# A change to a kernel

A Trainium2 kernel in raw Bass for eight cores. Each change is traced through the code before it is run; then its result is given, and at the end why.

## The inputs

From the reference program:

~~~python
D_MODEL = 2048
BATCH = 4
SEQ = 2048
DEPTH = 1
CHUNK = 64
N_PAST_CHUNKS = 8
BAND = (N_PAST_CHUNKS + 1) * CHUNK
ATTN_WIDTH = D_MODEL // 2
ATTN_HEAD_DIM = 64
ATTN_HEADS = ATTN_WIDTH // ATTN_HEAD_DIM
MAX_REL = 4 * CHUNK
REC_WIDTH = D_MODEL - ATTN_WIDTH
REC_HEAD_DIM = 128
REC_HEADS = REC_WIDTH // REC_HEAD_DIM
MIX_WIDTH = ATTN_WIDTH + REC_WIDTH
IN_PROJ_WIDTH = 3 * ATTN_WIDTH + 4 * REC_WIDTH
D_FF = ((8 * D_MODEL // 3 + 255) // 256) * 256
ALPHA = (2 * DEPTH) ** 0.25
BETA = (8 * DEPTH) ** -0.25
EPS = 1e-5
N_MOD = 6
def setup_inputs(seed: int = 0) -> dict:
    key = jax.random.key(seed)
    ks = jax.random.split(key, 20)
    f32 = jnp.float32
    nrm = lambda k, shape, s: jax.random.normal(k, shape, f32) * s
    return {
        "x": nrm(ks[0], (BATCH, SEQ, D_MODEL), 1.0),
        "c": nrm(ks[1], (BATCH, D_MODEL), 1.0),
        "w_ada": nrm(ks[2], (DEPTH, D_MODEL, N_MOD * D_MODEL), 0.5 * D_MODEL ** -0.5),
        "b_ada": nrm(ks[3], (DEPTH, N_MOD * D_MODEL), 0.01),
        "w_in": nrm(ks[4], (DEPTH, D_MODEL, IN_PROJ_WIDTH), D_MODEL ** -0.5),
        "rel_bias": nrm(ks[5], (DEPTH, ATTN_HEADS, 2 * MAX_REL + 1), 0.1),
        "attn_norm_g": 1.0 + nrm(ks[6], (DEPTH, ATTN_WIDTH), 0.02),
        "lb_logits": nrm(ks[7], (DEPTH + 1, REC_WIDTH), 0.1),
        "gnorm_g": 1.0 + nrm(ks[8], (DEPTH, REC_HEAD_DIM), 0.02),
        "w_o": nrm(ks[9], (DEPTH, MIX_WIDTH, D_MODEL), BETA * MIX_WIDTH ** -0.5),
        "ln1_g": 1.0 + nrm(ks[10], (DEPTH, D_MODEL), 0.02),
        "ln1_b": nrm(ks[11], (DEPTH, D_MODEL), 0.01),
        "w_ffn_in": nrm(ks[12], (DEPTH, D_MODEL, 2 * D_FF), D_MODEL ** -0.5),
        "w_ffn_out": nrm(ks[13], (DEPTH, D_FF, D_MODEL), BETA * D_FF ** -0.5),
        "ln2_g": 1.0 + nrm(ks[14], (DEPTH, D_MODEL), 0.02),
        "ln2_b": nrm(ks[15], (DEPTH, D_MODEL), 0.01),
    }
~~~

## The kernel

This version passes the check below. Parts that the changes do not touch are left out, as marked.

~~~python
import numpy as np
import concourse.bass as bass
import concourse.mybir as mybir
from concourse.bass_utils import run_bass_kernel_spmd
F32 = mybir.dt.float32
BF16 = mybir.dt.bfloat16
AF = mybir.ActivationFunctionType
ALU = mybir.AluOpType
AX = mybir.AxisListType
D = 2048
SEQ = 2048
NB = 4
# ... lines 13 to 18 left out
KB = 1024
class Sig:
# ... lines 21 to 25 left out
    def inc(self, ins, *event, by=1):
        ins.then_inc(self.h, by)
        self.n += by
        self.table[(self.name,) + event] = self.n
    def at(self, *event):
        if self.table["final"]:
            return self.table[(self.name,) + event]
        return 1
# ... lines 34 to 58 left out
    for ga in range(4):
# ... lines 60 to 67 left out
    bank, before, last, i = {}, {}, {}, 0
# ... lines 69 to 72 left out
        before[name] = last.get(b)
# ... lines 74 to 93 left out
def emit_program(table):
# ... lines 95 to 106 left out
    biasd = dt("biastab", [16, 128, 640], F32, kind="ExternalInput").ap()
# ... lines 108 to 119 left out
    RING, CONST, OT, HT, W = 0, 48 * KB, 67 * KB, 99 * KB, 163 * KB
    def sb(name, off, shape, dtype):
        return nc.alloc_sbuf_tensor_at("sb_" + name, shape, dtype, offset=BASE + off)
    con = [CONST]
    def const(name, shape, dtype):
        n = 2 if dtype == BF16 else 4
        for d_ in shape[1:]:
            n *= d_
        t = sb(name, con[0], shape, dtype)
        con[0] += (n + 31) // 32 * 32
        assert con[0] <= OT, con[0] - OT
        return t
    slot16 = [sb("slot%d" % i, RING + i * 16 * KB, [128, 16, 512], BF16) for i in range(3)]
    slot8 = [sb("half%d" % i, RING + i * 8 * KB, [128, 16, 256], BF16) for i in range(6)]
    ringE = [sb("ringE%d" % i, RING + i * 4 * KB, [128, 4, 512], BF16) for i in range(12)]
    ident_f = const("ident_f", [128, 128], F32)
    ident_b = const("ident_b", [128, 128], BF16)
    valid = const("valid", [128, NT], F32)
    modfm = const("modfm", [128, 96], F32)
    modT = const("modT", [128, 128], F32)
    epst = const("epst", [128, 1], F32)
    onec = const("onec", [128, 1], F32)
    lbt = const("lbt", [128, 8], F32)
    homl = const("homl", [128, 8], F32)
    lbh = const("lbh", [128, 8], F32)
    nq = const("nq", [128, 8], F32)
    c_f = const("c_f", [128, 16], F32)
    c_act = const("c_act", [128, 16], BF16)
    bada = const("bada", [128, 96], F32)
    lbl = const("lbl", [128, 16], F32)
    st6 = [const("st6_%d" % i, [128, 4, 6], F32) for i in range(8)]
    mvt = [const("mv_%d" % i, [128, 2], F32) for i in range(8)]
    sdt = [const("sd_%d" % i, [128, 1], F32) for i in range(8)]
    rst = [const("rs_%d" % i, [128, 1], F32) for i in range(8)]
    nmt = [const("nm_%d" % i, [128, 1], F32) for i in range(8)]
    smt = [const("smt_%d" % i, [128, 8], F32) for i in range(8)]
    nmx = const("nmx", [128, 2, 4], F32)
    ssum = const("ssum", [128, 2, 4], F32)
    oss = const("oss", [128, 4], F32)
    ott = const("ott", [128, 4], F32)
    oxx = const("oxx", [128, 4], F32)
    oln = const("oln", [128, 4], F32)
    ors = const("ors", [128, 4], F32)
    gex = const("gex", [128, 2], F32)
    dd = const("dd", [128, 2, 4], F32)
    G4 = [const("G4_%d" % i, [128, 2, 4], F32) for i in range(2)]
    e0 = [const("e0_%d" % i, [128, 2], F32) for i in range(2)]
    ssR = [const("ssR%d" % i, [128, 8], F32) for i in range(2)]
    lnR = const("lnR", [128, 8], F32)
    rsR = [const("rsR%d" % i, [128, 8], F32) for i in range(2)]
    junk = const("junk", [128, 2, 128], BF16)
    MIX = con[0]
    attn_t = const("attn_t", [128, 1024], F32)
    Sh = [const("Sh%d" % i, [128, 256], F32) for i in range(4)]
    V_ = sb("V_", MIX, [128, 256], F32)
    tmpS = sb("tmpS", MIX + KB, [128, 256], F32)
    Sbf = [sb("Sbf%d" % i, MIX + 2 * KB + i * 512, [128, 256], BF16) for i in range(2)]
    tok = [sb("tok%d" % i, MIX + 3 * KB + i * 512, [128, 256], BF16) for i in range(2)]
    cmask = const("cmask", [128, 128], F32)
    gng_t = const("gng_t", [128, 128], F32)
    atsb = [const("atsb%d" % i, [128, 256], BF16) for i in range(2)]
    onb2 = [const("onb2_%d" % i, [128, 256], BF16) for i in range(2)]
    mrow = const("mrow", [128, 512], BF16)
    big_r = const("big_r", [128, 128], F32)
    one_r = const("one_r", [128, 128], BF16)
    h2row = [sb("h2row%d" % i, MIX + i * 4 * KB, [128, 2048], BF16) for i in range(2)]
    jrow = sb("jrow", MIX + 8 * KB, [128, 2048], BF16)
    rb1 = sb("rb1", MIX, [128, 2048], F32)
    assert MIX + 12 * KB <= OT
    hT = [sb("hT%d" % i, HT + i * 16 * KB, [128, 16, 512], BF16) for i in range(4)]
    oT = sb("oT", OT, [128, 16, TOK], BF16)
    xb = [sb("xb%d" % i, OT + i * 8 * KB, [128, 2048], F32) for i in range(4)] + \
         [sb("xb%d" % (4 + i), HT + (32 + i * 8) * KB, [128, 2048], F32) for i in range(4)]
    xrow = {T: xb[T] for T in range(8)}
    xrow.update({8: xb[0], 9: xb[1], 10: xb[6], 11: xb[7], 12: xb[0], 13: xb[1], 14: xb[0], 15: xb[1]})
    S1bc = sb("S1bc", OT + 16 * KB, [128, 2048], F32)
    SH1bc = sb("SH1bc", OT + 24 * KB, [128, 2048], F32)
    hth = [sb("hth%d" % i, W + i * 4 * KB, [128, 2, 512], F32) for i in range(2)]
    hln = [sb("hln%d" % i, W + (8 + i * 4) * KB, [128, 2, 512], F32) for i in range(2)]
    hbb = [sb("hbb%d" % i, W + (16 + i * 4) * KB, [128, 2, 512], F32) for i in range(2)]
    hkh = [sb("hkh%d" % i, W + (24 + i * 2) * KB, [128, 2, 512], BF16) for i in range(2)]
    hkt = [sb("hkt%d" % i, W + (28 + i * 2) * KB, [128, 4, 256], BF16) for i in range(2)]
    hisb = [sb("hisb%d" % i, W + (32 + i * 4) * KB, [128, 8, 256], BF16) for i in range(2)]
    hrow = sb("hrow", W + 40 * KB, [128, 2048], BF16)
    ATT = [HT, W]
# ... lines 205 to 211 stand in the diff
    o_sb = sb("o_sb", W + 41 * KB, [128, 4, 64], F32)
    o_sq = sb("o_sq", W + 42 * KB, [128, 4, 64], F32)
    onb = [sb("onb%d" % i, W + 43 * KB + i * 512, [128, 256], BF16) for i in range(2)]
    isb = sb("isb", HT, [128, 8, 1024], BF16)
    th = sb("th", HT + 16 * KB, [128, 2, 512], F32)
    lnf = sb("lnf", HT + 20 * KB, [128, 2, 512], F32)
    bb = sb("bb", HT + 24 * KB, [128, 2, 512], F32)
    cc = sb("cc", HT + 28 * KB, [128, 2, 512], F32)
    gate = [sb("gate%d" % i, W + (8 + i * 4) * KB, [128, 4, 256], F32) for i in range(2)]
    sq = sb("sq", W + 16 * KB, [128, 2, 512], F32)
    ep = sb("ep", W + 20 * KB, [128, 2, 512], F32)
    nkT = [sb("nkT%d" % i, W + (24 + i * 2) * KB, [128, 2, 512], BF16) for i in range(2)]
    qtT = [sb("qtT%d" % i, W + (28 + i * 2) * KB, [128, 2, 512], BF16) for i in range(2)]
    t1 = [sb("t1_%d" % i, W + (32 + i * 4) * KB, [128, 4, 256], F32) for i in range(2)]
    x1all = sb("x1p", HT, [128, 8, 2048], F32)
    x1 = [x1all[:, (T + 4) % 8, :] for T in range(8)]
    g1bc = sb("g1bc", W, [128, 2048], F32)
    ln1g_t = sb("ln1g_t", W + 8 * KB, [128, 2048], F32)
    ln1b_t = sb("ln1b_t", W + 16 * KB, [128, 2048], F32)
    S2bc = sb("S2bc", W + 24 * KB, [128, 2048], F32)
    SH2bc = sb("SH2bc", W + 32 * KB, [128, 2048], F32)
    ztmp = [sb("ztmp%d" % i, W + 40 * KB + i * 2 * KB, [128, 512], F32) for i in range(2)]
    h2T = sb("h2T", OT, [128, 16, TOK], BF16)
    actall = sb("actT", HT, [128, 44, TOK], BF16)
    actT = [actall[:, (j + 16) % 44, :] for j in range(44)]
    sgb = [sb("sgb%d" % i, W + 40 * KB + i * 2 * KB, [128, 512], F32) for i in range(2)]
    adaX = sb("adaX", HT, [128, 16, 512], BF16)
    g2bc = sb("g2bc", W + 24 * KB, [128, 2048], F32)
    ln2g_t = sb("ln2g_t", OT, [128, 2048], F32)
    ln2b_t = sb("ln2b_t", OT + 8 * KB, [128, 2048], F32)
    zt = [sb("zt%d" % i, OT + 16 * KB + i * 2 * KB, [128, 512], F32) for i in range(8)]
    rb = [sb("rb0", W + 32 * KB, [128, 2048], F32), rb1]
    tmpy = sgb
    lowb = [nc.alloc_psum_tensor("pp_ps%d" % i, [128, 512], F32) for i in range(2)]
    S3 = nc.alloc_psum_tensor("pp_S", [128, 1536], F32)
    H3 = nc.alloc_psum_tensor("pp_H", [128, 1536], F32)
    ps = [lowb[0][:], lowb[1][:]] + [S3[:, i * 512:(i + 1) * 512] for i in range(3)] + [H3[:, i * 512:(i + 1) * 512] for i in range(3)]
    psb = [p.bitcast(BF16) for p in ps]
    psP = H3[:].bitcast(BF16)[:, 0:2048].rearrange("p (b c) -> p b c", b=2)[:, :, 0:640]
    def sig(name):
        return Sig(nc, name, table)
    consts = sig("consts")
    mconsts = sig("mconsts")
    w16_in = [sig("w16_in%d" % i) for i in range(3)]
    w8_in = [sig("w8_in%d" % i) for i in range(6)]
    ringE_in = [sig("ringE_in%d" % i) for i in range(12)]
    x_in = [sig("x_in%d" % i) for i in range(8)]
    adaX_in = sig("adaX_in")
    btab_in = [sig("btab_in%d" % i) for i in range(4)]
    mod_out = [sig("mod_out%d" % i) for i in range(3)]
    S1_in = sig("S1_in")
    SH1_in = sig("SH1_in")
    x1_in = [sig("x1_in%d" % i) for i in range(8)]
    ln1g_in = sig("ln1g_in")
    ln1b_in = sig("ln1b_in")
    ln2g_in = sig("ln2g_in")
    ln2b_in = sig("ln2b_in")
    g1_in = sig("g1_in")
    g2_in = sig("g2_in")
    S2_in = sig("S2_in")
    SH2_in = sig("SH2_in")
    x1_out = [sig("x1_out%d" % i) for i in range(8)]
    z_in = [sig("z_in%d" % i) for i in range(8)]
    z_out = [sig("z_out%d" % i) for i in range(8)]
    row_in = [sig("row_in%d" % i) for i in range(2)]
    o_out = [sig("o_out%d" % i) for i in range(2)]
    p_const = sig("p_const")
    pe_unit = sig("pe_unit")
    pe_tr = sig("pe_tr")
    pe_s = sig("pe_s")
    pe_pt = sig("pe_pt")
    pe_o = sig("pe_o")
    pe_at = sig("pe_at")
    pe_ds = sig("pe_ds")
    pe_w2 = sig("pe_w2")
    a_const = sig("a_const")
    a_ev = sig("a_ev")
    a_ln = sig("a_ln")
    a_rs = sig("a_rs")
    a_norm = sig("a_norm")
    a_h = sig("a_h")
    a_mod = sig("a_mod")
    a_exp = sig("a_exp")
    a_pt = sig("a_pt")
    a_oT = sig("a_oT")
    a_gate = sig("a_gate")
    a_sbf = sig("a_sbf")
    a_sq = sig("a_sq")
    a_ss = sig("a_ss")
    a_h2 = sig("a_h2")
    a_sg = sig("a_sg")
    v_const = sig("v_const")
    v_ev = sig("v_ev")
    v_mod = sig("v_mod")
    v_st = sig("v_st")
    v_mv = sig("v_mv")
    v_rs = sig("v_rs")
    v_h = sig("v_h")
    v_ln = sig("v_ln")
    v_add = sig("v_add")
    v_max = sig("v_max")
    v_on = sig("v_on")
    v_gate = sig("v_gate")
    v_nk = sig("v_nk")
    v_tok = sig("v_tok")
    v_state = sig("v_state")
    v_at = sig("v_at")
    v_o = sig("v_o")
    v_z1 = sig("v_z1")
    v_x1 = sig("v_x1")
    v_mu = sig("v_mu")
    v_h2 = sig("v_h2")
    v_act = sig("v_act")
    v_z = sig("v_z")
    v_out = sig("v_out")
    w_ada_v = w_ada.rearrange("(k p) n -> p k n", p=128)
    w_in_v = w_in.rearrange("(k p) n -> p k n", p=128)
    w_o_v = w_o.rearrange("(k p) n -> p k n", p=128)
    w_f1_v = w_f1.rearrange("(k p) n -> p k n", p=128)
    w_f2_v = w_f2.rearrange("(k p) n -> p k n", p=128)
    mflat = mscr.rearrange("a b -> (a b)")
    C_Q, C_K, C_V, C_QB, C_F, C_I, C_G = 0, 1024, 2048, 3072, 4096, 5120, 6144
    ADA_SLOT = {i: (i + 1) % 3 for i in range(8)}
    def ada_slot(nb):
        return ADA_SLOT[nb] if nb < 8 else (1 if nb == 19 else 2)
    def ada_place(nb):
        return (adaX, adaX_in) if nb >= 20 else (slot16[ada_slot(nb)], w16_in[ada_slot(nb)])
    def mod_row(which):
        return mflat[which * 2048:(which + 1) * 2048].unsqueeze(0).to_broadcast([128, 2048])
    def evac(name):
        s_ = v_ev if on_dve(name) else a_ev
        return s_, s_.at(*name)
    def pool_prog(g):
# ... lines 345 to 351 left out
        def load(sem, dst, d0, wd, src, s0, *event):
            for k0 in range(0, 16, 4):
                sem.inc(g.dma_start(out=dst[:, k0:k0 + 4, d0:d0 + wd], in_=src[:, k0:k0 + 4, s0:s0 + wd]), *event, by=16)
        def after(*unit):
            g.wait_ge(pe_unit.h, pe_unit.at(*unit))
        def load_ada(nb):
            if 3 <= nb < 8:
                after("A", nb - 3)
            elif nb == 19:
                after("V", 3, 15)
            elif nb == 20:
                g.wait_ge(v_h2.h, v_h2.at("d", 5))
            elif nb >= 8:
# ... lines 365 to 384 left out
        def load_fq(gr):
            if gr == 0:
                after("A", 19)
            elif gr == 1:
# ... lines 389 to 416 left out
        load_q(0)
        load_ada(10)
        load_v(0)
        load_ada(11)
        load_k(1)
        load_v(1)
        load_q(1)
        load_ada(12)
        load_ada(13)
        load_k(2)
        load_ada(14)
        load_q(2)
        load_ada(15)
        load_v(2)
        load_ada(16)
        load_k(3)
        load_q(3)
        load_ada(17)
        load_v(3)
        load_ada(18)
        after("A", 18)
        load(w16_in[2], slot16[2], 0, 512, w_in_v, C_I, "im", 0)
        after("Q", 3, 1, 1)
        after("K", 3, 3, 1)
        load(w16_in[0], slot16[0], 0, 512, w_in_v, C_I + 512, "im", 1)
        load_ada(19)
        load_fq(0)
        load_g(0)
        load_g(1)
        load_fq(1)
        load_fq(2)
        load_g(2)
        load_fq(3)
        load_g(3)
        after("QB", 2, 3, 1)
        load_wo(0, 1, "wo", 0)
        after("QB", 3, 3, 1)
        load_wo(1, 2, "wo", 1)
        after("G", 3, 15)
        load_wo(2, 0, "wo", 2)
        after("wo", 0, 3)
        load_wo(3, 1, "wo", 3)
        after("wo", 1, 7)
        load_wo(0, 2, "wo", 0, "again")
        for j2 in range(22):
            if j2 in (4, 6, 8, 10):
                load_ada(18 + j2 // 2)
            load_f1(j2)
        for n in range(44):
            nb, g4 = n // 11, n % 11
            if n < 12:
                after("f1", 39 + 2 * (n // 4), 1, "u")
            else:
                nbo, go = (n - 12) // 11, (n - 12) % 11
                if go < (10 if nbo == 2 else 9):
                    g.wait_ge(pe_w2.h, pe_w2.at(nbo, max(go, 1)))
                else:
                    after("f2", nbo, 7)
            i = (n + 4) % 12
            ringE_in[i].inc(g.dma_start(out=ringE[i][:], in_=w_f2_v[:, 4 * g4:4 * g4 + 4, nb * 512:(nb + 1) * 512]), n, by=16)
    def sp_prog(s):
        for d_, s_ in ((c_f, cfm), (lbl, lbfm), (ident_f, identd), (bada, badafm), (valid, validd)):
            consts.inc(s.dma_start(out=d_[:], in_=s_), "first", by=16)
        def x_load(T):
            x_in[T % 8].inc(s.dma_start(out=xrow[T][:], in_=xs[T * 128:(T + 1) * 128, :]), T, by=16)
        for T in range(8):
            x_load(T)
        for d_, s_ in ((cmask, cmaskd), (gng_t, gng), (attn_t, attng)):
            mconsts.inc(s.dma_start(out=d_[:], in_=s_), "all", by=16)
        s.wait_ge(a_mod.h, a_mod.at("T1"))
        mod_out[0].inc(s.dma_start(out=mscr[0:32, :], in_=modT[0:32, :]), "all", by=16)
        s.wait_ge(mod_out[0].h, mod_out[0].at("all"))
        s.wait_ge(pe_tr.h, pe_tr.at("x", 3, 3))
        S1_in.inc(s.dma_start(out=S1bc[:], in_=mod_row(1)), "row", by=16)
        SH1_in.inc(s.dma_start(out=SH1bc[:], in_=mod_row(0)), "row", by=16)
        x_load(8)
        x_load(9)
        s.wait_ge(pe_tr.h, pe_tr.at("x", 7, 3))
        x_load(10)
        x_load(11)
# ... lines 497 to 509 stand in the diff
        s.wait_ge(pe_o.h, pe_o.at("a", 3, 15, 1))
        g1_in.inc(s.dma_start(out=g1bc[:], in_=mod_row(2)), "row", by=16)
        def x1_load(T):
            x1_in[T].inc(s.dma_start(out=x1[T], in_=xs[1024 + T * 128:1024 + (T + 1) * 128, :]), "x", by=16)
        s.wait_ge(pe_unit.h, pe_unit.at("G", 3, 15))
        for T in range(4):
            x1_load(T)
        s.wait_ge(pe_o.h, pe_o.at("r", 7, 3))
        s.wait_ge(v_gate.h, v_gate.at("qt", 7, 1))
        for T in range(4, 8):
            x1_load(T)
        s.wait_ge(v_o.h, v_o.at("t1", 7, 3))
        ln1g_in.inc(s.dma_start(out=ln1g_t[:], in_=ln1g), "row", by=16)
        ln1b_in.inc(s.dma_start(out=ln1b_t[:], in_=ln1b), "row", by=16)
        S2_in.inc(s.dma_start(out=S2bc[:], in_=mod_row(4)), "row", by=16)
        s.wait_ge(v_o.h, v_o.at("fin", 7, 3))
        SH2_in.inc(s.dma_start(out=SH2bc[:], in_=mod_row(3)), "row", by=16)
        for T in range(8):
            s.wait_ge(v_x1.h, v_x1.at("b", T))
            x1_out[T].inc(s.dma_start(out=zscr[T * 128:(T + 1) * 128, :], in_=x1[T]), "x1", by=16)
        s.wait_ge(a_mod.h, a_mod.at("T3"))
        mod_out[2].inc(s.dma_start(out=mscr[80:96, :], in_=modT[0:16, :]), "all", by=16)
        s.wait_ge(mod_out[2].h, mod_out[2].at("all"))
        s.wait_ge(v_h2.h, v_h2.at("d", 7))
        g2_in.inc(s.dma_start(out=g2bc[:], in_=mod_row(5)), "row", by=16)
        s.wait_ge(pe_unit.h, pe_unit.at("f1", 43, 1, "u"))
        def z_load(nb, T):
            if nb > 0:
                s.wait_ge(z_out[T].h, z_out[T].at(nb - 1))
                s.wait_ge(v_st.h, v_st.at("out", nb - 1, T))
            else:
                s.wait_ge(x1_out[T].h, x1_out[T].at("x1"))
            z_in[T].inc(s.dma_start(out=zt[T][:], in_=zscr[T * 128:(T + 1) * 128, nb * 512:(nb + 1) * 512]), nb, by=16)
        def row_load(T):
            s.wait_ge(z_out[T].h, z_out[T].at(2))
            if T >= 2:
                s.wait_ge(o_out[T % 2].h, o_out[T % 2].at(T - 2))
            row_in[T % 2].inc(s.dma_start(out=rb[T % 2][:, 0:1536], in_=zscr[T * 128:(T + 1) * 128, 0:1536]), T, by=16)
        for T in range(8):
            z_load(0, T)
        ln2g_in.inc(s.dma_start(out=ln2g_t[:], in_=ln2g), "row", by=16)
        ln2b_in.inc(s.dma_start(out=ln2b_t[:], in_=ln2b), "row", by=16)
        for nb in range(3):
            for T in range(8):
                s.wait_ge(v_z.h, v_z.at("z", nb, T))
                z_out[T].inc(s.dma_start(out=zscr[T * 128:(T + 1) * 128, nb * 512:(nb + 1) * 512], in_=zt[T][:]), nb, by=16)
            for T in range(8):
                z_load(nb + 1, T)
        row_load(0)
        row_load(1)
        for T in range(8):
            for hf in range(2):
                s.wait_ge(v_out.h, v_out.at("b", T, hf))
                o_out[T % 2].inc(s.dma_start(out=outd[T * 128:(T + 1) * 128, hf * 1024:(hf + 1) * 1024], in_=rb[T % 2][:, hf * 1024:(hf + 1) * 1024]), T, by=16)
            if T < 6:
                row_load(T + 2)
        for i in range(2):
            s.wait_ge(o_out[i].h, o_out[i].at(6 + i))
    def pe_prog(pe):
        seen = set()
        def once(sem, *event):
            if (sem.name,) + event not in seen:
                seen.add((sem.name,) + event)
                pe.wait_ge(sem.h, sem.at(*event))
        def need_h(*tiles):
            for T in tiles:
                if T < 8:
                    once(a_h, "x", T, 2)
                    once(v_h, "x", T, 3)
                else:
                    once(a_h, "x", T, 1)
        def unit(kind, *arg, lo=0, hi=16):
            name = (kind,) + arg
            bank = ps[UNIT_BANK[name]]
            if lo == 0:
                if UNIT_BEFORE[name] is not None:
                    sem, count = evac(UNIT_BEFORE[name])
                    pe.wait_ge(sem.h, count)
            if kind == "A":
                nb, = arg
# ... lines 590 to 600 left out
            elif kind in ("F", "QB"):
# ... lines 602 to 604 left out
            elif kind in ("K", "Q"):
# ... lines 606 to 609 left out
            elif kind == "I":
                gr, T = arg
                w, c0, wd = slot16[gr % 2], 256, 256
            elif kind == "V":
# ... lines 614 to 616 left out
            elif kind == "J":
# ... lines 618 to 645 left out
        def x_tr(T):
            pe.wait_ge(a_norm.h, a_norm.at("x", T))
            for q in range(4):
                if T > 0 and q % 2 == 0:
                    pe.wait_ge(a_h.h, a_h.at("x", T - 1, q))
                elif T > 0:
# ... lines 652 to 656 left out
        def ln_tr(T):
            pe.wait_ge(v_ln.h, v_ln.at("b", T))
# ... lines 659 to 678 left out
        def k_ds(gr, tg):
# ... lines 680 to 689 left out
            pe_ds.inc(mm, "h", gr, tg)
# ... lines 691 to 753 left out
        def scores(ga, T, pair):
            par = ga % 2
            pr = pair
            if T == 8 and pair == 0:
# ... lines 758 to 760 left out
            was = (ga, T) if pair == 1 else before_a(ga, T)
            if was is not None:
                pe.wait_ge(v_add.h, v_add.at(*was, 1 - pair))
            elif ga == 0:
# ... lines 765 to 770 left out
            for hd in range(2):
                rows = slice(hd * 64, (hd + 1) * 64)
                q = qT[par][rows, pr, off:off + 128]
                for lo, hi in ((512, 640), (0, 512)) if hd == 0 else ((384, 640), (0, 384)):
                    if hd == 1 and lo == 0:
                        pe.wait_ge(pe_s.h, pe_s.at("shared", ga, T, pair))
                    o_ = S3[:, hd * 640 + lo:hd * 640 + hi]
# ... lines 778 to 781 left out
                    if lo == 512:
                        pe_s.inc(mm, "shared", ga, T, pair)
            pe_s.inc(mm, ga, T, pair)
        def p_tr(ga, T, pair):
            was = (ga, T) if pair == 1 else before_a(ga, T)
            if was is not None:
                pe.wait_ge(a_pt.h, a_pt.at(*was, 1 - pair))
            else:
                pe.wait_ge(a_h.h, a_h.at("x", 15, 1))
            for hd in range(2):
                pe.wait_ge(a_exp.h, a_exp.at(ga, T, 2 * pair + hd))
                for jb in range(5):
                    mm = pe.transpose(psP[:, hd, jb * 128:(jb + 1) * 128], Pb[pair][:, hd, jb * 128:(jb + 1) * 128], ident_b[:])
            pe_pt.inc(mm, ga, T, pair)
        def p_v(ga, T, pair):
            par = ga % 2
            if T == 8 and pair == 0:
# ... lines 799 to 801 left out
            if pair == 0:
# ... lines 803 to 807 left out
            elif before_a(ga, T) is not None:
                pe.wait_ge(a_oT.h, a_oT.at("a", *before_a(ga, T)))
            pe.wait_ge(a_pt.h, a_pt.at(ga, T, pair))
            for hd in range(2):
                h = 2 * pair + hd
                for jb in range(5):
                    mm = pe.matmul(ps[7][:, h * 64:(h + 1) * 64], PTb[pair][:, hd, jb * 128:(jb + 1) * 128], vt[par][:, T - 8 + jb, h * 64:(h + 1) * 64], start=jb == 0, stop=jb == 4)
            pe_o.inc(mm, "a", ga, T, pair)
# ... lines 816 to 822 left out
        for ga in range(4):
# ... lines 824 to 861 left out
        def ds_o(n, p):
# ... lines 863 to 869 left out
            if not last_of_group(n, p):
                if p > 0:
                    pe.wait_ge(v_state.h, v_state.at("tmp", n, p - 1))
                elif n % 2 == 1:
                    pe.wait_ge(v_state.h, v_state.at("tmp", n - 1, 3))
                elif n > 0:
# ... lines 876 to 878 left out
                pe_ds.inc(mm, "r", n, p)
# ... lines 880 to 896 left out
        for n in range(8):
            gr, tg = n // 2, 2 + n % 2
            if n == 0:
                pe.wait_ge(v_add.h, v_add.at(3, 15, 1))
# ... lines 901 to 939 left out
        def wo(nb, T, lo=0, hi=16):
# ... lines 941 to 945 left out
            elif nb == 0:
                once(w16_in[i], "wo", 0, "again")
            if lo == 0:
# ... lines 949 to 952 left out
                elif n < 16:
                    pe.wait_ge(v_z1.h, v_z1.at("m", *WO[n - 3]))
                elif n < 19:
                    pe.wait_ge(a_oT.h, a_oT.at("r", 7, 3))
                elif n < 22:
# ... lines 958 to 1022 left out
        after = {2: 4, 3: 5, 4: 6, 5: 7}
# ... lines 1024 to 1087 left out
    def act_prog(a):
# ... lines 1089 to 1136 left out
        def h_i(gr, T):
            bank = unit("I", gr, T)
            if gr >= 2:
                a.wait_ge(pe_ds.h, pe_ds.at("h", gr - 2, T // 4))
# ... lines 1141 to 1201 left out
        def proj(kind, ga, *arg):
# ... lines 1203 to 1207 left out
            elif kind == "Q":
                tq, pr = arg
                ins = act(qT[par][:, pr, tq * 512:(tq + 1) * 512], bank, AF.Copy, scale=-0.125)
            elif kind == "V":
# ... lines 1212 to 1233 left out
        def p_exp(ga, T, h):
# ... lines 1235 to 1238 left out
            a_exp.inc(act(Pb[h // 2][:, h % 2, :], sS[:, h % 2, :], AF.Exp, scale=-1.0, bias=nmx[:, T % 2, h:h + 1], accum_out=ssum[:, T % 2, h:h + 1]), ga, T, h)
        def p_out(ga, T, pair):
            a.wait_ge(pe_pt.h, pe_pt.at(ga, T, pair))
            was = before_a(ga, T)
            if was is not None:
                a.wait_ge(pe_o.h, pe_o.at("a", *was, pair))
            a_pt.inc(act(PTb[pair][:], psP, AF.Copy), ga, T, pair)
# ... lines 1246 to 1254 left out
        for ga in range(4):
# ... lines 1256 to 1321 left out
        def r_sbf(n, p):
            if p >= 2:
                a.wait_ge(pe_o.h, pe_o.at("r", n, p - 2))
            elif n > 0:
# ... lines 1326 to 1329 left out
            elif n % 2 == 0:
# ... lines 1331 to 1475 left out
    def dve_prog(v):
# ... lines 1477 to 1494 left out
        v_const.inc(v.tensor_copy(out=ident_b[:], in_=ident_f[:]), "ident_b")
        v_const.inc(v.tensor_tensor(out=lbl[:, 0:8], in0=lbl[:, 0:8], in1=lbl[:, 8:16], op=ALU.subtract), "lbl")
        v.wait_ge(a_const.h, a_const.at("lbt"))
        v_const.inc(v.tensor_scalar(out=homl[:], in0=lbt[:], scalar1=-0.25, scalar2=0.25, op0=ALU.mult, op1=ALU.add), "homl")
        v_const.inc(v.tensor_scalar(out=lbh[:], in0=lbt[:], scalar1=0.25, scalar2=0.75, op0=ALU.mult, op1=ALU.add), "lbh")
        v_const.inc(v.tensor_scalar(out=nq[:], in0=lbt[:], scalar1=0.25, scalar2=-0.25, op0=ALU.mult, op1=ALU.add), "nq")
# ... lines 1501 to 1510 left out
        v_mod.inc(v.tensor_tensor(out=modfm[:, 0:32], in0=ps[7][:, 0:32], in1=bada[:, 0:32], op=ALU.add), "m1")
        v.wait_ge(v_mod.h, v_mod.at("m1"))
        v_mod.inc(v.tensor_scalar(out=modfm[:, 16:32], in0=modfm[:, 16:32], scalar1=1.0, scalar2=None, op0=ALU.add), "sc1")
        v.wait_ge(v_mod.h, v_mod.at("sc1"))
        def ln_a(T):
            v.wait_ge(S1_in.h, S1_in.at("row"))
            v.wait_ge(v_mv.h, v_mv.at("x", T))
            v_ln.inc(v.scalar_tensor_tensor(out=xrow[T][:], in0=xrow[T][:], scalar=mvt[T % 8][:, 0:1], in1=S1bc[:], op0=ALU.subtract, op1=ALU.mult), "a", T)
        def ln_b(T):
            v.wait_ge(SH1_in.h, SH1_in.at("row"))
            v.wait_ge(a_rs.h, a_rs.at("x", T))
            v.wait_ge(v_ln.h, v_ln.at("a", T))
            if T > 8:
                v.wait_ge(pe_tr.h, pe_tr.at("hrow", T - 1, 1))
            v_ln.inc(v.scalar_tensor_tensor(out=hrow[:], in0=xrow[T][:], scalar=rst[T % 8][:, 0:1], in1=SH1bc[:], op0=ALU.mult, op1=ALU.add), "b", T)
# ... lines 1526 to 1537 left out
                v_nk.inc(v.scalar_tensor_tensor(out=hkh[tg][:], in0=hth[tg][:], scalar=1.0, in1=hln[tg][:], op0=ALU.subtract, op1=ALU.mult), "h", gr, tg)
        def h_tok(gr, tg):
            v.wait_ge(pe_tr.h, pe_tr.at("kh", gr, tg))
            if gr > 0:
                v.wait_ge(pe_ds.h, pe_ds.at("h", gr - 1, tg))
            v_tok.inc(v.tensor_copy(out=hkt[tg][:].rearrange("p t d -> p (t d)"), in_=psb[3]), "h", gr, tg)
        def h_state(gr, tg):
            v.wait_ge(pe_ds.h, pe_ds.at("h", gr, tg))
            if tg == 0:
                v.wait_ge(a_gate.h, a_gate.at("gex", gr))
                for hh in range(2):
                    hs = slice(hh * 128, (hh + 1) * 128)
                    ins = v.tensor_scalar(out=Sh[gr][:, hs], in0=ps[4][:, hs], scalar1=gex[:, hh:hh + 1], scalar2=None, op0=ALU.mult)
            else:
                v.wait_ge(v_state.h, v_state.at("h", gr, 0))
                ins = v.tensor_tensor(out=Sh[gr][:], in0=Sh[gr][:], in1=ps[4][:, 0:256], op=ALU.add)
            v_state.inc(ins, "h", gr, tg)
        def proj(kind, ga, *arg):
            name = (kind, ga) + arg
            par = ga % 2
            v.wait_ge(pe_unit.h, pe_unit.at(*name))
            bank = ps[UNIT_BANK[name]]
            if kind == "K":
                tg, pr = arg
                ins = v.tensor_copy(out=kT[par][:, pr, (tg - 1) * 512:tg * 512], in_=bank)
            elif kind == "Q":
                tq, pr = arg
                ins = v.tensor_scalar(out=qT[par][:, pr, tq * 512:(tq + 1) * 512], in0=bank, scalar1=-0.125, scalar2=None, op0=ALU.mult)
            elif kind == "V":
                ins = v.tensor_copy(out=vt[par][:, arg[0] - 4, :], in_=bank[:, 0:256])
            elif kind == "J":
                ins = v.tensor_copy(out=isb[:, ga - 8, 512:1024], in_=bank)
            else:
                ins = v.tensor_tensor(out=modfm[:, 4 * ga:4 * ga + 4], in0=bank[:, 0:4], in1=bada[:, 4 * ga:4 * ga + 4], op=ALU.add)
            v_ev.inc(ins, *name)
        for T in range(8):
            x_quarter(T, 1)
            x_quarter(T, 3)
        stats(8)
        stats(9)
        h_chain(0)
        for gr in range(1, 4):
            T = 6 + 2 * gr
            ln_a(T)
            ln_b(T)
            h_tok(gr - 1, 0)
            ln_a(T + 1)
            h_state(gr - 1, 0)
            h_tok(gr - 1, 1)
            if gr < 3:
                stats(T + 2)
            h_state(gr - 1, 1)
            if gr < 3:
                stats(T + 3)
            ln_b(T + 1)
            proj("A", 7 + gr)
            h_chain(gr)
        proj("K", 0, 1, 1)
        stats(14)
        stats(15)
        h_tok(3, 0)
        proj("K", 0, 2, 1)
        h_state(3, 0)
        h_tok(3, 1)
        proj("V", 0, 5)
        proj("V", 0, 7)
        h_state(3, 1)
        ln_a(14)
        proj("V", 0, 9)
        ln_b(14)
        proj("V", 0, 11)
        ln_a(15)
        ln_b(15)
        proj("Q", 0, 0, 1)
        proj("K", 0, 3, 1)
        proj("V", 0, 13)
        proj("V", 0, 15)
        proj("Q", 0, 1, 1)
        proj("A", 11)
        def before_a(ga, T):
            return (ga, T - 1) if T > 8 else ((ga - 1, 15) if ga > 0 else None)
        def add_max(ga, T, pair):
            v.wait_ge(pe_s.h, pe_s.at(ga, T, pair))
            v.wait_ge(btab_in[2 * pair].h, btab_in[2 * pair].at(ga))
            v.wait_ge(btab_in[2 * pair + 1].h, btab_in[2 * pair + 1].at(ga))
            if pair == 1:
# ... lines 1624 to 1630 stand in the diff
                h = 2 * pair + hd
                v_max.inc(v.tensor_reduce(out=nmx[:, T % 2, h:h + 1], in_=sS[:, hd, :], axis=AX.X, op=ALU.min), ga, T, h)
        def o_square(ga, T):
            v.wait_ge(pe_o.h, pe_o.at("a", ga, T, 1))
            v_on.inc(v.tensor_copy(out=o_sb[:].rearrange("p h d -> p (h d)"), in_=ps[7][:, 0:256]), "copy", ga, T)
            v.wait_ge(a_exp.h, a_exp.at(ga, T, 3))
            v_on.inc(v.scalar_tensor_tensor(out=ott[:], in0=ssum[:, T % 2, :], scalar=EPS, in1=ssum[:, T % 2, :], op0=ALU.mult, op1=ALU.mult), "t", ga, T)
            v.wait_ge(v_on.h, v_on.at("copy", ga, T))
            v_on.inc(v.tensor_tensor(out=o_sq[:], in0=o_sb[:], in1=o_sb[:], op=ALU.mult), "sq", ga, T)
            v.wait_ge(v_on.h, v_on.at("sq", ga, T))
            v_on.inc(v.tensor_reduce(out=oss[:], in_=o_sq[:], axis=AX.X, op=ALU.add), "ss", ga, T)
            v.wait_ge(v_on.h, v_on.at("ss", ga, T))
            v_on.inc(v.scalar_tensor_tensor(out=oxx[:], in0=oss[:], scalar=1.0 / 64, in1=ott[:], op0=ALU.mult, op1=ALU.add), "x", ga, T)
        def o_scale(ga, T):
            v.wait_ge(a_rs.h, a_rs.at("a", ga, T))
            v_on.inc(v.tensor_tensor(out=o_sb[:], in0=o_sb[:], in1=ors[:].unsqueeze(2).to_broadcast([128, 4, 64]), op=ALU.mult), "n", ga, T)
            v.wait_ge(v_on.h, v_on.at("n", ga, T))
            if ga == 0 and T == 8:
                v.wait_ge(mconsts.h, mconsts.at("all"))
            if ga > 0 or T >= 10:
                gp, Tp = (ga, T - 2) if T >= 10 else (ga - 1, T + 6)
                v.wait_ge(pe_tr.h, pe_tr.at("onb", gp, Tp))
            v_on.inc(v.tensor_tensor(out=onb[T % 2][:].rearrange("p (h d) -> p h d", h=4), in0=o_sb[:],
                                     in1=attn_t[:, ga * 256:(ga + 1) * 256].rearrange("p (h d) -> p h d", h=4), op=ALU.mult), "onb", ga, T)
        for ga in range(4):
            for s in range(8):
                T = 8 + s
                was = before_a(ga, T)
                ends = [u[:-2] for u in attn_units(ga, s) if u[-1] == 16 and on_dve(u[:-2])]
                add_max(ga, T, 0)
                if was is not None:
                    o_square(*was)
                if len(ends) == 2:
                    proj(*ends[0])
                add_max(ga, T, 1)
                if was is not None:
                    o_scale(*was)
                proj(*ends[-1])
                if (ga, s) in ADA_ATTN:
                    proj("A", ADA_ATTN[ga, s])
        v.wait_ge(v_ev.h, v_ev.at("A", 19))
        v_mod.inc(v.tensor_scalar(out=modfm[:, 64:80], in0=modfm[:, 64:80], scalar1=1.0, scalar2=None, op0=ALU.add), "sc2")
        v_state.inc(v.memset(ps[4][64:128, 0:256], 0.0), "at0")
        def r_scan(n):
            for hh in range(2):
                v.wait_ge(a_gate.h, a_gate.at("ln", n, hh))
                if n > 0:
                    v.wait_ge(a_gate.h, a_gate.at("e0", n - 1))
                v_gate.inc(v.tensor_tensor_scan(out=bb[:, hh, :], data0=onec[:].to_broadcast([128, 512]), data1=lnf[:, hh, :], initial=0.0,
                                                op0=ALU.mult, op1=ALU.add), "scan", n, hh)
                v.wait_ge(v_gate.h, v_gate.at("scan", n, hh))
                bv = bb[:, hh, :].rearrange("p (j t) -> p j t", t=128)
                v_gate.inc(v.tensor_tensor(out=cc[:, hh, :].rearrange("p (j t) -> p j t", t=128), in0=bv, in1=bv[:, :, 63:64].to_broadcast([128, 4, 128]),
                                           op=ALU.subtract), "c", n, hh)
            v.tensor_tensor(out=dd[:, :, 0:3], in0=bb[:, :, 191:512:128], in1=bb[:, :, 63:384:128], op=ALU.subtract)
            v_gate.inc(v.tensor_tensor(out=dd[:, :, 3:4], in0=bb[:, :, 511:512], in1=bb[:, :, 447:448], op=ALU.subtract), "dd", n)
        def r_nk(n):
            gr = n // 2
            for hh in range(2):
                v.wait_ge(a_gate.h, a_gate.at("en", n, hh))
                if n >= 2:
                    v.wait_ge(pe_at.h, pe_at.at(n - 2, 3))
                v_nk.inc(v.scalar_tensor_tensor(out=nkT[n % 2][:, hh, :], in0=th[:, hh, :], scalar=1.0, in1=lnf[:, hh, :], op0=ALU.subtract, op1=ALU.mult), "r", n, hh)
                v.wait_ge(a_gate.h, a_gate.at("ep", n, hh))
                v.wait_ge(a_ev.h, a_ev.at("QB", gr, 2 + n % 2, hh))
                if n >= 2:
                    v.wait_ge(pe_o.h, pe_o.at("r", n - 2, 3))
                hd = gr * 2 + hh
                v_gate.inc(v.scalar_tensor_tensor(out=qtT[n % 2][:, hh, :], in0=sq[:, hh, :], scalar=nq[:, hd:hd + 1], in1=ep[:, hh, :], op0=ALU.mult, op1=ALU.mult), "qt", n, hh)
        def r_init(n):
            v.wait_ge(a_sbf.h, a_sbf.at(n, 0))
            if n % 2 == 1:
                v.wait_ge(v_state.h, v_state.at("V", n - 1, 3))
            src = Sh[n // 2] if n % 2 == 0 else V_
            for hh in range(2):
                hs = slice(hh * 128, (hh + 1) * 128)
                ins = v.tensor_scalar(out=V_[:, hs], in0=src[:, hs], scalar1=e0[n % 2][:, hh:hh + 1], scalar2=None, op0=ALU.mult)
            v_state.inc(ins, "V0", n)
        def r_mask(n, p):
            v.wait_ge(pe_tr.h, pe_tr.at("nk", n, p))
            if p >= 2:
                v.wait_ge(pe_ds.h, pe_ds.at("r", n, p - 2))
            elif n > 0:
# ... lines 1714 to 1720 left out
        def r_post(n, p):
            gr, tg = n // 2, 2 + n % 2
            if not (n % 2 == 1 and p == 3):
                v.wait_ge(pe_ds.h, pe_ds.at("r", n, p))
# ... lines 1725 to 1736 left out
        def r_fin(n, p):
# ... lines 1738 to 1741 left out
            elif n > 0:
# ... lines 1743 to 2033 left out
~~~

## The check

Each version is built for the chip and then run in the instruction-level simulator with its race detector on. The run must end, and the outputs must be finite and agree with the reference within bounds. A version can fail by a data race, a semaphore race, a deadlock, NaN or inf, wrong values, a read of memory that it has not written, or a refusal by the build. The simulator fills memory that was never written with NaN and refuses most reads of bytes that still belong to an earlier tile.

## Change 1, to the kernel above

~~~diff
--- before.py
+++ after.py
@@ -205,7 +205,7 @@
     kT = [sb("kT%d" % i, ATT[i], [128, 2, 1536], BF16) for i in range(2)]
     vt = [sb("vt%d" % i, ATT[i] + 6 * KB, [128, 12, 256], BF16) for i in range(2)]
     qT = [sb("qT%d" % i, ATT[i] + 12 * KB, [128, 2, 1024], BF16) for i in range(2)]
-    btab = sb("btab", W + 16 * KB, [128, 4, 640], F32)
+    btab = [sb("btab0", W + 16 * KB, [128, 4, 640], F32), sb("btab1", OT + 16 * KB, [128, 4, 640], F32)]
     sS = sb("sS", W + 26 * KB, [128, 2, 640], F32)
     Pb = [sb("P%d" % i, W + 31 * KB + i * 2560, [128, 2, 640], BF16) for i in range(2)]
     PTb = [sb("PT%d" % i, W + 36 * KB + i * 2560, [128, 2, 640], BF16) for i in range(2)]
@@ -497,13 +497,15 @@
         for T in range(12, 16):
             s.wait_ge(v_ln.h, v_ln.at("b", T - 4 if T < 14 else T - 2))
             x_load(T)
-        s.wait_ge(pe_ds.h, pe_ds.at("h", 3, 1))
-        for h in range(4):
-            btab_in[h].inc(s.dma_start(out=btab[:, h, :], in_=biasd[h]), 0, by=16)
-        for ga in range(1, 4):
+        for ga in range(4):
+            if ga == 0:
+                s.wait_ge(pe_ds.h, pe_ds.at("h", 3, 1))
+            elif ga == 1:
+                s.wait_ge(v_ln.h, v_ln.at("b", 15))
+            else:
+                s.wait_ge(v_add.h, v_add.at(ga - 2, 15, 1))
             for h in range(4):
-                s.wait_ge(v_add.h, v_add.at(ga - 1, 15, h // 2))
-                btab_in[h].inc(s.dma_start(out=btab[:, h, :], in_=biasd[ga * 4 + h]), ga, by=16)
+                btab_in[h].inc(s.dma_start(out=btab[ga % 2][:, h, :], in_=biasd[ga * 4 + h]), ga, by=16)
         s.wait_ge(a_mod.h, a_mod.at("T2"))
         mod_out[1].inc(s.dma_start(out=mscr[32:80, :], in_=modT[32:80, :]), "all", by=16)
         s.wait_ge(mod_out[1].h, mod_out[1].at("all"))
@@ -1624,7 +1626,7 @@
                 v.wait_ge(a_exp.h, a_exp.at(ga, T, 1))
             elif before_a(ga, T) is not None:
                 v.wait_ge(a_exp.h, a_exp.at(*before_a(ga, T), 3))
-            v_add.inc(v.tensor_tensor(out=sS[:].rearrange("p h u -> p (h u)"), in0=S3[:, 0:1280], in1=btab[:, 2 * pair:2 * pair + 2, :].rearrange("p h u -> p (h u)"),
+            v_add.inc(v.tensor_tensor(out=sS[:].rearrange("p h u -> p (h u)"), in0=S3[:, 0:1280], in1=btab[ga % 2][:, 2 * pair:2 * pair + 2, :].rearrange("p h u -> p (h u)"),
                                       op=ALU.subtract), ga, T, pair)
             v.wait_ge(v_add.h, v_add.at(ga, T, pair))
             for hd in range(2):
~~~

### Trace

1. The diff, hunk by hunk.
 - Allocation: `btab` becomes a list. `btab0` stays at W + 16 KB and `btab1` is new at OT + 16 KB, each [128, 4, 640] F32.
 - `sp_prog`: the loads for `ga` 0..3 go to `btab[ga % 2]`. The waits become `pe_ds` ("h",3,1), `v_ln` ("b",15), `v_add` (0,15,1) and `v_add` (1,15,1). The semaphores are still `btab_in[0..3]`, +16 per load.
 - `add_max`: the `in1` operand becomes `btab[ga % 2][:, 2 * pair:2 * pair + 2, :]`.

2. Bytes of the new buffer. One table is 4 * 640 * 4 = 10240 bytes per partition, exactly 10 KB, so `btab1` covers OT + 16 KB to OT + 26 KB. OT runs from 67 KB to HT at 99 KB, so the buffer fits inside the region. `btab0` covers W + 16 to W + 26 KB and ends where `sS` begins, as in the passing code.

3. Does `btab1` land on live data at its first write? Among the buffers at those bytes are `S1bc` (OT + 16 to 24), `SH1bc` (OT + 24 to 32), `xb[2]`, `xb[3]`, and `oT` from slice 8 on. (`oT` is 16 slices in 32 KB, 2 KB each, so `btab1` lies over slices 8 to 12.)
 The rows in `xb[2]` and `xb[3]` are T = 2 and 3; later rows use `xb[0]`, `xb[1]`, `xb[6]` and `xb[7]`. `S1bc` is loaded over `xb[2]` only after `pe_tr.at("x", 3, 3)`.
 The printed reads of `S1bc` and `SH1bc` are in `ln_a` and `ln_b`. The last of them are `ln_a(15)` and `ln_b(15)`, and `ln_b(15)` waits for `v_ln` ("a",15). The `ga` = 1 load waits for `v_ln` ("b",15), so both reads have finished. That closes it.

4. Does `oT` collide with `btab1` during attention or afterwards? Attention output is 1024 wide, so it fills 8 slices, OT to OT + 16 KB. The recurrent output takes slices 8 to 15. The exact `a_oT` writes are left out.
 The last use of `btab1` is `add_max(3, 15, 1)`. PE begins the recurrent loop at n = 0 with `pe.wait_ge(v_add.h, v_add.at(3, 15, 1))`, and recurrent outputs depend on PE work after that point. On the printed lines no overlap is shown.

5. Later reuse of `btab0`. Its last reader is now `add_max(2, 15, 1)`, earlier than before, when `ga` = 3 read it too. `sq` and `ep`, which share W + 16 to 24 KB, belong to the recurrent phase. Nothing gets tighter here.

6. Are the table overwrites ordered after their reads? `ga` = 2 writes `btab[0]` after `v_add.at(0, 15, 1)`, the last subtraction of `ga` = 0. `ga` = 3 writes `btab[1]` after `v_add.at(1, 15, 1)`, the last of `ga` = 1. Pair 1 is the later of the two pairs, so heads 0 and 1 are covered too. The data reuse is sound in both cases.

7. Operand legality. `btab[ga % 2][:, 2 * pair:2 * pair + 2, :]` is [128, 2, 640], 1280 elements flattened, matching `S3[:, 0:1280]` and `sS`. It is one PSUM input and one SBUF input on VectorE, at partition 0. Parity agrees between writer and reader: `ga` 0 and 2 use table 0, `ga` 1 and 3 use table 1. No subscript of the old single tensor remains in the printed code.

8. Can SP block for ever? `v_ln` ("b",15) is signalled on DVE ahead of the attention loop, from row data loaded earlier on SP, so it does not need the `ga` = 1 table. `v_add` (0,15,1) needs only the `ga` = 0 table, already issued; `v_add` (1,15,1) needs the `ga` = 1 table, also issued. The following wait, `a_mod` "T2", previously stood behind `v_add` (2,15,1), so SP reaches it earlier. No cycle appears.

9. Semaphore counts. Each `btab_in[h]` gets four DMAs of 16: targets are 16 for `ga` 0, 32 for `ga` 1, 48 for `ga` 2 and 64 for `ga` 3. `add_max` waits on `btab_in[2 * pair].at(ga)` and `btab_in[2 * pair + 1].at(ga)`. Is load `ga` known to be complete when load `ga` + 1 is issued on the same semaphore?
 In the old code it was. The `ga` = 1 load of head h waited for `v_add` (0,15,h // 2), and DVE had passed its wait on `btab_in[h]` >= 16 before that add.

10. The new first trip. SP issues the four `ga` = 0 loads once `pe_ds` ("h",3,1) arrives, then waits only for `v_ln` ("b",15). On DVE, `ln_b(15)` comes after `h_state(3, 1)` but before any `add_max`, and `add_max` holds the only printed wait on `btab_in`. `ln_b(15)` itself waits on `SH1_in`, `a_rs`, `v_ln` and `pe_tr`, none of which shows that the table arrived.
 So the `ga` = 1 load of head 0 can be issued while the `ga` = 0 load of head 0 is still in flight, both adding to `btab_in[0]`. The Trainium skill's DMA page says that a 128-partition transfer is spread over 16 engines, each posting +1 when its own share lands, and that completion is not FIFO per issuing engine.
 Example: 12 engines of the `ga` = 0 load and 4 of the `ga` = 1 load have posted. The count is 16, the wait in `add_max(0, 8, 0)` passes, and four shares of `btab0` are still missing.

11. Could SP queue order save it? Both loads come from SP on one ring set, but the same page describes exactly this case: two DMAs in flight sharing a semaphore can satisfy the earlier wait, and one semaphore per in-flight slot is needed. Here the slots doubled to two while `btab_in` kept one semaphore per head. This suspicion does not close.

12. The later trips have the same shape. `v_add` (0,15,1) proves that the `ga` = 0 load finished, not the `ga` = 1 load. The `ga` = 2 load can therefore add to the count on which the wait for 32 depends. `v_add` (1,15,1) likewise does not prove the `ga` = 2 load, so the wait for 48 can be met by `ga` = 3 increments.

13. Weighing. Placement, reuse, parity, shapes and liveness all close. The fault is on `btab_in[0..3]`: the wait for 16 can be met by a mixture of `ga` = 0 and `ga` = 1 increments, because nothing orders the second load after completion of the first. The order is missing on every schedule, although the actual arrival times might be benign. An early read of `btab0` would be its consequence, so the forecast is a semaphore race reported first, on the `ga` = 0 and `ga` = 1 loads.

Verdict before the run: it fails with a semaphore race (chance of passing: 6 in 100).

### Result

The version failed with a semaphore race.

~~~text
SemaphoreRace: DVE (I-16976) waits for semaphore $132 btab_in0 >= 16, which can be met by SP (I-20512) (incremented it to 16) and also by SP (I-20517) (incremented it to 32): on hardware the wait may pass after either.
~~~

## Trying a fix

Step 10 found this: the DVE wait I-16976 for `btab_in0` >= 16 is `add_max`'s for `ga` = 0, SP I-20512 is that load, and I-20517 is `ga` = 1's. Step 12's later trips need the same order, so each load must follow completion of its predecessor on `btab_in[h]`.

~~~diff
--- before.py
+++ after.py
@@ -506,4 +506,6 @@
                 s.wait_ge(v_add.h, v_add.at(ga - 2, 15, 1))
             for h in range(4):
+                if ga > 0:
+                    s.wait_ge(btab_in[h].h, btab_in[h].at(ga - 1))
                 btab_in[h].inc(s.dma_start(out=btab[ga % 2][:, h, :], in_=biasd[ga * 4 + h]), ga, by=16)
         s.wait_ge(a_mod.h, a_mod.at("T2"))
~~~

SP now waits for 16, 32 and 48 before the loads of `ga` 1, 2 and 3, so every later increment comes after the increments that the earlier wait counted. The counts stay 16 to 64, no buffer or semaphore is added, and SP waits only for loads it has already issued, so no cycle arises. The remaining risk is an overlap of `btab1` with a left-out access in OT; steps 3 and 4 make that unlikely. Chance of passing: 90 in 100.

The patched version passed the check.

The patch cures the fault and keeps both tables; the run confirms this in the simulator, and the patched version was not run on a chip. "each load must follow completion of its predecessor" is true only while `btab_in[h]` is shared: a semaphore per table and head would need no such wait. The patch gives up having two loads of one head in flight, and SP's later work queues behind the added waits. No other place needs mending.

## Why change 1 failed

An increment that a wait for at least a count did not count is safe when it is ordered after that wait, or after the increments that the wait counted. The Trainium skill's DMA page gives the reason: two DMAs in flight on one semaphore can fill the earlier count, with stale partitions observed on trn2; a chip can read an incomplete table. Before the change, `v_add.at(ga - 1, 15, h // 2)` came after DVE's wait for the earlier table and protected the count.

The trace in hindsight. The forecast was right, and step 10 decided it. Step 11 rightly refused queue order as a cure. The message settles the first trip; the mixtures for 32 and 48 in step 12 were not reported, though the code leaves them open. Step 4 rested partly on left-out `a_oT` writes; the patched version keeps `btab1` at the same place, which answers that doubt for the simulator. Some sentences are false. Step 12 says that `v_add` (0,15,1) proves that the `ga` = 0 load finished, but by step 10 the wait for 16 in front of that addition can pass on a mixture, so in the failing version it does not prove even that. Step 6 says that the data reuse is sound in both cases, and step 13 counts reuse as closed. The overwrites do follow the reads, but for the same reason nothing orders the `ga` = 2 load after the last writes of the `ga` = 0 load into `btab[0]`, nor the `ga` = 3 load after those of the `ga` = 1 load into `btab[1]`. The added waits order these writes too.

To carry over. When one DMA buffer becomes two and the loads run ahead, check whether the wait before each load proves that the earlier wait on its completion semaphore has passed; otherwise wait for the earlier load's full count before issuing the next, or give each buffer its own semaphore.
